# A change to a kernel

A Trainium2 kernel in Tile for eight cores. Each change is traced through the code before it is run; then its result is given, and at the end why.

## The inputs

From the reference program:

~~~python
D_MODEL = 2048
BATCH = 1
SEQ = 256
DEPTH = 2
ATTN_WIDTH = D_MODEL // 2
DIFF_HEAD_DIM = 64
DIFF_HEADS = ATTN_WIDTH // (2 * DIFF_HEAD_DIM)
S5_WIDTH = D_MODEL // 2
S5_GROUP = 16
S5_GROUPS = S5_WIDTH // S5_GROUP
S5_STATE = 64
IN_WIDTH = 3 * ATTN_WIDTH + S5_WIDTH
MIX_WIDTH = ATTN_WIDTH + S5_WIDTH
Q_BLOCK = 128
RWKV_HEAD = 64
RWKV_HEADS = D_MODEL // RWKV_HEAD
DECAY_LORA = 96
AAA_LORA = 96
GATE_LORA = 256
D_FF = -(-8 * D_MODEL // (3 * 256)) * 256
N_EVEN = (DEPTH + 1) // 2
N_ODD = DEPTH // 2
RMS_EPS = 1e-6
GN_EPS = 64e-5
F32 = jnp.float32
kernel_name = "hybrid_diffattn_s5_rwkv7_sandwich"
~~~

The reference program's inputs, by name, type and shape, before any split over the cores:

~~~text
x: bfloat16 [1, 256, 2048]
norm_gains: bfloat16 [2, 4, 2048]
ev_w_in: bfloat16 [1, 2048, 4096]
ev_lambda_qk: bfloat16 [1, 4, 64]
ev_attn_subln: bfloat16 [1, 128]
ev_s5_lambda_re: bfloat16 [1, 64, 64]
ev_s5_lambda_im: bfloat16 [1, 64, 64]
ev_s5_log_dt: bfloat16 [1, 64]
ev_s5_b_re: bfloat16 [1, 64, 64, 16]
ev_s5_b_im: bfloat16 [1, 64, 64, 16]
ev_s5_c_re: bfloat16 [1, 64, 16, 64]
ev_s5_c_im: bfloat16 [1, 64, 16, 64]
ev_s5_d: bfloat16 [1, 64, 16]
ev_s5_w_glu: bfloat16 [1, 1024, 1024]
ev_w_out: bfloat16 [1, 2048, 2048]
od_mu: bfloat16 [1, 6, 2048]
od_w_r: bfloat16 [1, 2048, 2048]
od_w_k: bfloat16 [1, 2048, 2048]
od_w_v: bfloat16 [1, 2048, 2048]
od_w0: bfloat16 [1, 2048]
od_w1: bfloat16 [1, 2048, 96]
od_w2: bfloat16 [1, 96, 2048]
od_a0: bfloat16 [1, 2048]
od_a1: bfloat16 [1, 2048, 96]
od_a2: bfloat16 [1, 96, 2048]
od_g1: bfloat16 [1, 2048, 256]
od_g2: bfloat16 [1, 256, 2048]
od_k_k: bfloat16 [1, 2048]
od_k_a: bfloat16 [1, 2048]
od_r_k: bfloat16 [1, 32, 64]
od_ln_w: bfloat16 [1, 2048]
od_ln_b: bfloat16 [1, 2048]
od_w_o: bfloat16 [1, 2048, 2048]
ffn_w_gate: bfloat16 [2, 2048, 5632]
ffn_w_up: bfloat16 [2, 2048, 5632]
ffn_w_down: bfloat16 [2, 5632, 2048]
~~~

## The kernel

This version passes the check below. Parts that the changes do not touch are left out, as marked.

~~~python
import math
import numpy as np
from concourse import mybir, bass
from concourse.kernels.custom_comms.mesh import tile_mesh_allgather_device, tile_mesh_alltoall_device
BF = mybir.dt.bfloat16
F32 = mybir.dt.float32
I32 = mybir.dt.int32
U16 = mybir.dt.uint16
ALU = mybir.AluOpType
AF = mybir.ActivationFunctionType
AX = mybir.AxisListType
G8 = [list(range(8))]
C8 = ("core_a", "core_b", "hbm")
NH = 2
TT = 32 // NH
TP = TT + 1
D = 2048
NF = 16
DECAY = math.exp(-0.5)
CEN = DECAY * 64.0
MAGIC = 12582912.0
def input_shard_spec():
# ... lines 23 to 50 left out
def kernel(tc, ins, outs):
    nc = tc.nc
    V, S, P, T, SY = nc.vector, nc.scalar, nc.gpsimd, nc.tensor, nc.sync
    out = outs[0]
    LNEXP = "natural_log_exp_and_others"
# ... lines 56 to 61 left out
    cp = cp_cm.__enter__()
    mx_cm = tc.sbuf_pool(name="mx", bufs=1)
    mx = mx_cm.__enter__()
    def pst(shape, dt=F32):
        t = ps.tile([128, 512], F32, tag="ps", name="ps")
        v = t[:]
        if dt == BF:
            v = v.bitcast(BF)
        n = 1
        for s in shape[1:]:
            n *= s
        v = v[: shape[0], :n]
        if len(shape) == 3:
            v = v.rearrange("p (a b) -> p a b", a=shape[1])
        elif len(shape) == 4:
            v = v.rearrange("p (a b c) -> p a b c", a=shape[1], b=shape[2])
        return v
    def sb(shape, dt, name, pool=None, **kw):
        return (pool or wp).tile(shape, dt, name=name, **kw)
    def lastb(ap, n):
        return ap.unsqueeze(len(ap.shape)).to_broadcast([*ap.shape, n])
    def midb(ap, n, axis=1):
        shp = list(ap.shape)
        shp.insert(axis, n)
        return ap.unsqueeze(axis).to_broadcast(shp)
    table = [None]
    def tab(name):
        if table[0] != name:
            (S.preload_act_table_set if isinstance(name, str) else S.preload_act_table)(name)
            table[0] = name
    PEt, ACt, DVt, SPt = (getattr(mybir.EngineType, n) for n in ("PE", "Activation", "DVE", "SP"))
# ... lines 93 to 99 left out
    for n in range(2):
        (SY if n == 0 else S).dma_start(out=xt[:, n, :], in_=x[128 * n:128 * (n + 1), :])
    gmat = sb([128, 128], BF, "gmat")
    S.dma_start(out=gmat[:], in_=ins["norm_gains"].rearrange("l j (f p) -> (l j f) p", p=128))
# ... lines 104 to 139 left out
    SY.dma_start(out=xo34[TP:2 * TP, :], in_=x[bass.ds(pid_sp * 16 + 127, TP), :])
    w_glu = sb([128, 8, 128], BF, "w_glu", mx)
    SY.dma_start(out=w_glu[:], in_=ins["ev_s5_w_glu"][0].rearrange("(r p) c -> p r c", p=128))
    w_out = sb([128, 2, D], BF, "w_out", mx)
    for k in range(2):
        SY.dma_start(out=w_out[:, k, :], in_=ins["ev_w_out"][0][bass.ds(pid_sp * 128 + 1024 * k, 128), :])
    queued, gates = [], []
    def gate(ins):
        gates.append(ins)
    def load(out_, in_):
        d = SY.dma_start(out=out_, in_=in_)
        for dep in gates + queued[-2:-1]:
            tc.add_manual_dep(d.ins, dep.ins.name, mybir.DependencyInfo(mybir.DependencyClass.Sync, mybir.DependencyReason.DATA), reason="paced load")
        gates.clear()
        queued.append(d)
# ... lines 155 to 159 left out
    def load_gu(l, q, ks=(0, 1), ld=None):
        for k in ks:
            nm = ("ffn_w_gate", "ffn_w_up")[k]
            (ld or load)(gus[q][:, :, k, :], ins[nm][l, 512 * q:512 * (q + 1), :].rearrange("(f p) c -> p f c", p=128))
    def load_dn(l, q):
        for k in range(2):
            r0 = 256 * q + 128 * k
            n = min(128, 704 - r0)
            load(dns[q][:n, k, :], ins["ffn_w_down"][l, r0:r0 + n, :])
    def hold(t, src):
        P.tensor_copy(t, src)
# ... lines 171 to 186 left out
    for lv in range(7):
        b = 1 << lv
        base = 2 * b * (cc_ // b)
        lvs += [(pp_ >= base) & (pp_ < base + b), (pp_ >= base + b) & (pp_ < base + 2 * b)]
    lv_tab = nc.inline_tensor(np.concatenate(lvs, axis=1).astype(np.uint16), name="lv_tab")
    tt_ = np.arange(128)[None, :]
    tri_tab = nc.inline_tensor((np.concatenate([tt_ > pp_, tt_ >= pp_], axis=1) * 0x3F80).astype(np.uint16), name="tri_tab")
    lvm = sb([128, 7, 2, 64], U16, "lvm")
    m256 = sb([128, 2, 128], BF, "m256")
# ... lines 196 to 198 left out
    for q in range(3):
        load_gu(0, q, ld=lambda o, i: SY.dma_start(out=o, in_=i))
    tab(LNEXP)
    ident = sb([128, 128], BF, "ident")
    ones = sb([128, 128], BF, "ones")
# ... lines 204 to 206 left out
    V.memset(ones[:], 1.0)
    warmt = sb([128, 512], BF, "warmt", mx, tag="pe")
    V.memset(warmt[:], 0.0)
    V.memset(onesf[:], 1.0)
    V.memset(bones[:], 0.0)
# ... lines 212 to 227 left out
    V.tensor_copy(iotf[:], ioti[:])
    abias = sb([128, 2, 256], F32, "abias", mx, tag="abi2")
    distf = sb([128, 2, 256], F32, "distf", mx, tag="pe")
    V.tensor_copy(distf[:], disti[:])
    def rsqrt(o, i, scale, e):
        S.activation(o, i, AF.Ln, scale=scale, bias=eps[e][:])
        S.activation(o, o, AF.Exp, scale=-0.5)
    def sigmoid(o, e):
        S.activation(e, e, AF.Exp, scale=-1.0)
        S.activation(e, e, AF.Ln, bias=onesf[:e.shape[0], 0:1])
        S.activation(o, e, AF.Exp, scale=-1.0)
    def warm(n, src):
        p = pst([128, 512])
        for _ in range(n):
            T.matmul(p, lhsT=ones[:], rhs=src, start=True, stop=True)
    warm(8, warmt[:])
    gains = sb([128, 2, 4, NF], F32, "gains")
    ssq = sb([128, 2], F32, "ssq")
# ... lines 246 to 249 left out
    for n in range(2):
        S.activation(junk[:], xt[:, n, :], AF.Square, accum_out=ssq[:, n:n + 1])
    pq = []
    for q in range(4):
# ... lines 254 to 263 left out
        if q == 3:
            for k in range(4):
                f = 4 * q + k
                S.activation(xT[:, f, :], pq[q][:, k, :], AF.Copy, scale=gains[:, 0, 0, f:f + 1])
        else:
            V.tensor_tensor(xT[:, 4 * q:4 * q + 4, :], pq[q], lastb(gains[:, 0, 0, 4 * q:4 * q + 4], 256), op=ALU.mult)
    pv = sb([128, 24], F32, "pv")
# ... lines 271 to 278 left out
    rsqrt(rstd_p[:], ssq[:], 1.0 / D, "rms")
    S.activation(dts[:], pd_, AF.Exp)
    dgs = sb([128, 2, 128], F32, "dgs", mx, tag="jnk")
    for n in range(2):
        V.tensor_scalar(dgs[:, n, :], identf[:], rstd_p[:, n:n + 1], None, op0=ALU.mult)
    prb = pst([128, 256])
    for n in range(2):
        T.matmul(prb[:, 128 * n:128 * n + 128], lhsT=onesf[:], rhs=dgs[:, n, :], start=True, stop=True)
    def proj(j):
        p = pst([128, 256])
        for f in range(NF):
            T.matmul(p, lhsT=w_in[:, f, j, :], rhs=xT[:, f, :], start=(f == 0), stop=(f == NF - 1))
        return p
# ... lines 292 to 309 left out
    TWO_PI = 6.283185
    V.tensor_scalar_min(lr[:], pv[:, 0:4], -1e-4)
    V.tensor_mul(tmp4[:], lr[:], dts[:])
    S.activation(mag[:], tmp4[:], AF.Exp)
    lprod = sb([128, 2, 64], F32, "lprod")
    lsum = sb([128, 2], F32, "lsum")
    lexp = sb([128, 2], F32, "lexp")
    nlam = sb([128, 1], F32, "nlam")
    subl = sb([128, 1], F32, "subl")
    V.tensor_mul(phr[:], li, dts[:])
    V.tensor_scalar_mul(phr[:], phr[:], 1.0 / (2 * math.pi))
    V.tensor_scalar(rnd4[:], phr[:], MAGIC, -MAGIC, op0=ALU.add, op1=ALU.add)
    V.tensor_sub(phr[:], phr[:], rnd4[:])
    lq4 = lq[:].rearrange("p (a b) d -> p a b d", b=2)
    V.tensor_mul(lprod[:], lq4[:, :, 0, :], lq4[:, :, 1, :])
    V.reduce_sum(lsum[:], lprod[:], axis=AX.X)
    S.activation(lexp[:], lsum[:], AF.Exp)
    V.tensor_scalar_mul(subl[:], pv[:, 9:10], 0.8)
    V.tensor_mul(den[:], lr[:], lr[:])
    V.tensor_mul(t4d[:], li, li)
    V.tensor_add(den[:], den[:], t4d[:])
    V.reciprocal(den[:], den[:])
    for i in range(4):
        V.tensor_scalar(phs[:, i, :], iotf[:], phr[:, i:i + 1], None, op0=ALU.mult)
    V.tensor_scalar(phr_r[:], phs[:], MAGIC, -MAGIC, op0=ALU.add, op1=ALU.add)
    V.tensor_sub(phs[:], phs[:], phr_r[:])
    tab(AF.Sin)
    S.activation(cs4[:, 1, :], phr[:], AF.Sin, scale=TWO_PI)
    S.activation(ab4[:], phr[:], AF.Abs)
    S.activation(cs4[:, 0, :], ab4[:], AF.Sin, scale=-TWO_PI, bias=hpi[:])
    S.activation(phr_r[:], phs[:], AF.Abs)
    S.activation(tabs[:, 0], phr_r[:], AF.Sin, scale=-TWO_PI, bias=hpi[:])
    S.activation(tabs[:, 1], phs[:], AF.Sin, scale=TWO_PI)
    V.tensor_sub(nlam[:], lexp[:, 1:2], lexp[:, 0:1])
    V.tensor_scalar_add(nlam[:], nlam[:], -0.2)
# ... lines 345 to 361 left out
    BT = sb([128, 2, 4, 128], BF, "BT", mx)
    CT = sb([128, 3, 4, 128], BF, "CT", mx)
    for k in range(2):
# ... lines 365 to 370 left out
            T.transpose(p_[:, i, :], cd[:, 2 * i:2 * i + 2, :].rearrange("p a b -> p (a b)"), ident[:])
        if k == 0:
            S.copy(CT[:, 0], p_)
            S.activation(CT[:, 1], p_, AF.Copy, scale=-1.0)
        else:
            S.activation(CT[:, 2], p_, AF.Copy, scale=-1.0)
    V.tensor_scalar(abias[:], distf[:], slope[:], None, op0=ALU.mult)
    P.affine_select(out=abias[:], in_=abias[:], pattern=[[128, 2], [-1, 256]], compare_op=ALU.is_ge, fill=-1e30, base=0, channel_multiplier=1)
    for k in range(2):
        V.tensor_mul(bb[:, k], bsm[:, k], lastb(fre[:, 0], 16))
        V.tensor_mul(bt1[:], bsm[:, 1 - k], lastb(fre[:, 1], 16))
        V.tensor_tensor(bb[:, k], bb[:, k], bt1[:], op=ALU.add if k else ALU.subtract)
        b6 = bds[k][:].rearrange("p (i z) -> p i z", z=160)
        for hh in range(2):
            hp = slice(64 * hh, 64 * hh + 64)
            V.tensor_copy(b6[hp, :, 16 * hh:16 * hh + 16], bb[hp, k])
    pbt = []
    for k in range(2):
        p_ = pst([128, 4, 128], BF)
        for i in range(4):
            T.transpose(p_[:, i, :], bds[k][:, 128 * i:128 * i + 128], ident[:])
        pbt.append(p_)
    for k in range(2):
        S.copy(BT[:, k], pbt[k])
    V.tensor_mul(qT[:], pq_, rbc[:])
    zz = sb([128, 2, 4, 256], BF, "zz", mx, tag="phr")
    zin = sb([128, 2, 4, 256], BF, "zin", mx, tag="phs2")
    xc = sb([128, 4, 4, 256], BF, "xc", mx, tag="xtc")
    mts = {}
    def s5_rot(i):
        pb = pst([128, 2, 256])
        for k in range(2):
            T.matmul(pb[:, k, :], lhsT=BT[:, k, i, :], rhs=uT[:], start=True, stop=True)
        pbb = sb([128, 2, 256], BF, "pbb", mx, bufs=2)
        S.copy(pbb[:], pb)
        m = sb([128, 2, 2, 256], BF, "mrot", mx, bufs=2)
        V.tensor_tensor(m[:, 0], pbb[:], midb(tabs[:, 0, i, :], 2), op=ALU.mult)
        V.tensor_tensor(m[:, 1], pbb[:], midb(tabs[:, 1, i, :], 2), op=ALU.mult)
        P.tensor_tensor(zin[:, 0, i, :], m[:, 0, 0, :], m[:, 1, 1, :], op=ALU.add)
        P.tensor_tensor(zin[:, 1, i, :], m[:, 0, 1, :], m[:, 1, 0, :], op=ALU.subtract)
    def s5_scan(i):
        for k in range(2):
            V.tensor_tensor_scan(zz[:, k, i, :], mag[:, i:i + 1].to_broadcast([128, 256]), zin[:, k, i, :], 0.0, op0=ALU.mult, op1=ALU.add)
        V.tensor_tensor(xc[:, i, 0:2, :], zz[:, :, i, :], midb(tabs[:, 0, i, :], 2), op=ALU.mult)
        V.tensor_tensor(xc[:, i, 2:4, :], zz[:, :, i, :], midb(tabs[:, 1, i, :], 2), op=ALU.mult)
    def s5_out(i):
        for n, (cm, pr) in enumerate(((0, 0), (1, 3), (2, 2), (2, 1))):
            T.matmul(py, lhsT=CT[:, cm, i, :], rhs=xc[:, i, pr, :], start=(i == 0 and n == 0), stop=(i == 3 and n == 3))
    s5_rot(0)
    s5_rot(1)
    pk_ = proj(1)
    V.tensor_mul(kT[:], pk_, rbc[:])
    s5_scan(0)
    s5_rot(2)
    pva = []
    for n in range(2):
        p = pst([128, 128])
        for f in range(NF):
            T.matmul(p, lhsT=xT[:, f, 128 * n:128 * n + 128], rhs=w_in[:, f, 2, :], start=(f == 0), stop=(f == NF - 1))
        S.activation(va[:, n, :], p, AF.Copy, scale=rstd_p[:, n:n + 1])
    s5_scan(1)
    s5_rot(3)
    py = pst([128, 256])
    s5_out(0)
    s5_out(1)
    tab(AF.Gelu_apprx_tanh)
    xo = [sb([128, NF, TP], F32, f"xo{h}") for h in range(NH)]
    pxo = pst([128, NF, 2 * TP], BF)
    for f in range(NF):
        T.transpose(pxo[:, f, :], xo34[:, 128 * f:128 * f + 128], ident[:2 * TP, :2 * TP])
    for h in range(NH):
        S.copy(xo[h][:], pxo[:, :, TP * h:TP * h + TP])
    V.tensor_scalar(xo[0][:, :, 0], xo[0][:, :, 0], has[:], None, op0=ALU.mult)
    sc = sb([128, 2, 2, 256], F32, "sc", mx, tag="jnk")
    pe = sb([128, 2, 2, 256], BF, "pe", mx, tag="pe")
    psc = {}
    for t in range(2):
        kn = 128 * (t + 1)
        for j in range(2):
            p = pst([128, 256])
            T.matmul(p[:, :kn], lhsT=qT[64 * j:64 * j + 64, 128 * t:128 * t + 128], rhs=kT[64 * j:64 * j + 64, :kn], start=True, stop=True)
            psc[t, j] = p
    s5_scan(2)
    s5_out(2)
    s5_scan(3)
    s5_out(3)
    for t, j in ((0, 0), (0, 1)):
        kn = 128 * (t + 1)
        V.scalar_tensor_tensor(sc[:, t, j, :kn], psc[t, j][:, :kn], 0.125, abias[:, t, :kn], op0=ALU.mult, op1=ALU.add)
    ysum = sb([128, 256], F32, "ysum", mx, tag="ysum")
    V.scalar_tensor_tensor(ysum[:], uT[:], pv[:, 8:9], py, op0=ALU.mult, op1=ALU.add)
    yg = sb([128, 256], BF, "yg", mx)
    S.activation(yg[:], ysum[:], AF.Gelu_apprx_tanh)
    yall = sb([128, 8, 256], BF, "yall", mx, tag="xT")
    tile_mesh_allgather_device(tc, yall[:], yg[:], "R p f -> S p R f", replica_groups=G8)
    hold(gus[3][0:1, 0, :, 0], yall[0:1, 0, 0:2])
    load_gu(0, 3)
    load_dn(0, 0)
    tab("exp_and_others")
    mxv = sb([128, 2, 2], F32, "mxv", mx)
    sm = sb([128, 2, 2], F32, "sm", mx)
    rs = sb([128, 2, 2], F32, "rs", mx)
    pc = sb([128, 2, 256], BF, "pc", mx, tag="pc")
    pcT = sb([128, 3, 128], BF, "pcT", mx)
    for t in range(2):
        kn = 128 * (t + 1)
        if t:
            for j in range(2):
                V.scalar_tensor_tensor(sc[:, t, j, :kn], psc[t, j][:, :kn], 0.125, abias[:, t, :kn], op0=ALU.mult, op1=ALU.add)
        V.tensor_reduce(mxv[:, t, :], sc[:, t, :, :kn], axis=AX.X, op=ALU.max, negate=True)
        for j in range(2):
            S.activation(pe[:, t, j, :kn], sc[:, t, j, :kn], AF.Exp, bias=mxv[:, t, j:j + 1], accum_out=sm[:, t, j:j + 1])
    for t in range(2):
        kn = 128 * (t + 1)
        V.reciprocal(rs[:, t, :], sm[:, t, :])
        V.tensor_mul(rs[:, t, 1:2], rs[:, t, 1:2], nlam[:])
        V.tensor_scalar(pe[:, t, 1, :kn], pe[:, t, 1, :kn], rs[:, t, 1:2], None, op0=ALU.mult)
        V.scalar_tensor_tensor(pc[:, t, :kn], pe[:, t, 0, :kn], rs[:, t, 0:1], pe[:, t, 1, :kn], op0=ALU.mult, op1=ALU.add)
    pg = pst([128, 256])
    for r in range(8):
        T.matmul(pg, lhsT=w_glu[:, r, :], rhs=yall[:, r, :], start=(r == 0), stop=(r == 7))
    ppt = pst([128, 3, 128], BF)
    for n, (t, kb) in enumerate(((0, 0), (1, 0), (1, 1))):
        T.transpose(ppt[:, n, :], pc[:, t, 128 * kb:128 * kb + 128], ident[:])
    V.tensor_copy(pcT[:], ppt)
    pat = pst([128, 256])
    T.matmul(pat[:, 0:128], lhsT=va[:, 0, :], rhs=pcT[:, 0, :], start=True, stop=True)
    T.matmul(pat[:, 128:256], lhsT=va[:, 0, :], rhs=pcT[:, 1, :], start=True, stop=False)
    T.matmul(pat[:, 128:256], lhsT=va[:, 1, :], rhs=pcT[:, 2, :], start=False, stop=True)
    sg = sb([128, 256], F32, "sg", mx, tag="ysum")
    mixT = sb([128, 2, 256], BF, "mixT", mx)
    arp = sb([128, 256], F32, "arp", mx, tag="rbc")
    S.activation(sg[:], pg, AF.Tanh, scale=0.5)
    tab(LNEXP)
    asq = sb([128, 256], BF, "asq", mx)
    S.activation(asq[:], pat, AF.Square)
    pss = pst([128, 256])
    T.matmul(pss, lhsT=ones[:], rhs=asq[:], start=True, stop=True)
    rsqrt(arp[:], pss, 1.0 / 128, "sub")
    V.tensor_scalar(sg[:], sg[:], 0.5, 0.5, op0=ALU.mult, op1=ALU.add)
    V.tensor_mul(mixT[:, 1, :], sg[:], yg[:])
    V.scalar_tensor_tensor(mixT[:, 0, :], pat, subl[:], arp[:], op0=ALU.mult, op1=ALU.mult)
    mu = sb([128, 6, NF], F32, "mu")
    p_ = pst([128, 96], BF)
    T.transpose(p_, mumat[:], ident[:96, :96])
    for d0, s0, n in ((0, 1, 1), (1, 4, 2), (3, 2, 2), (5, 0, 1)):
        V.tensor_copy(mu[:, d0:d0 + n, :].rearrange("p j f -> p (j f)"), p_[:, NF * s0:NF * (s0 + n)])
    p_ = pst([128, 14], BF)
    T.transpose(p_, vecr[:], ident[:14, :14])
    V.tensor_copy(pv[:, 10:24], p_)
    def new_send(l, h):
        nt = TT if l else TP
        snd = sb([128, 8 * NF * TP], BF, f"snd{h}", cp, tag=f"snd{h}")[:, :8 * NF * nt].rearrange("p (s f t) -> p s f t", s=8, f=NF)
        if l == 0 and h == 0:
            P.memset(snd[:, 0, :, 0], 0.0)
        return snd
    def put(g, p, l, h, snds):
        cpy = S.copy if g % 2 else V.tensor_copy
        p4 = p.rearrange("p f (s t) -> p s f t", s=8)
        fs = slice(4 * g, 4 * g + 4)
        if l:
            cpy(snds[h][:, :, fs, :], p4)
            return
        cpy(snds[h][:, :, fs, 1:], p4)
        cpy(snds[h][:, 1:8, fs, 0], p4[:, 0:7, :, TT - 1])
        if h == 0:
            cpy(snds[1][:, 0, fs, 0], p[:, :, 127])
    def mix_out(w, rhs, l, h, snds):
        for g in range(4):
            p = pst([128, 4, 128])
            for q in range(4):
                f = 4 * g + q
                for k in range(2):
                    T.matmul(p[:, q, :], lhsT=w[:, k, 128 * f:128 * f + 128], rhs=rhs(k), start=(k == 0), stop=(k == 1))
            put(g, p, l, h, snds)
            yield
    hs = [None, None]
    hk, hvr, xms = [None] * 2, [None] * 2, [None] * 2
    def boundary(snd, h, l, j, wm=0):
        nt = TT if l else TP
        rcv = sb([128, 8 * NF * TP], BF, f"rcv{h}", cp, tag=f"rcv{h}")[:, :8 * NF * nt].rearrange("p (s f) -> p s f", s=8)
        tile_mesh_alltoall_device(tc, rcv, snd.rearrange("p s f t -> p s (f t)"), replica_groups=G8, stream=f"b{h}")
        if wm:
            warm(wm, snd[:, 6:8, :, 0:16].rearrange("p s f t -> p (s f) t"))
        yield
        tile = lambda nm, dt, n=nt: sb([128, NF * TP], dt, f"{nm}{h}", cp, tag=f"{nm}{h}")[:, :NF * n].rearrange("p (f t) -> p f t", f=NF)
        flat = lambda t: t.rearrange("p f t -> p (f t)")
        xv = xo[h][:, :, TP - nt:]
        pm = pst([128, NF, nt])
        sq = tile("sq", BF)
        mg = tile("mg", F32)
        def square_sum(sq, n):
            p = pst([128, n])
            for f in range(NF):
                T.matmul(p, lhsT=ones[:], rhs=sq[:, f, :], start=(f == 0), stop=(f == NF - 1))
            return p
        for q in range(8):
            m = T.matmul(flat(pm), lhsT=ident[:], rhs=rcv[:, q, :], start=(q == 0), stop=(q == 7))
            if q == 0:
                seen["rcv", h] = m
        S.activation(sq, pm, AF.Square)
        V.tensor_tensor(mg, pm, lastb(gains[:, l, j, :], nt), op=ALU.mult)
        yield
        ps1 = square_sum(sq, nt)
        r1 = sb([128, TP], F32, f"r1{h}", cp)
        tab(LNEXP)
        rsqrt(r1[:, :nt], ps1, 1.0 / D, "rms")
        V.tensor_tensor(mg, mg, midb(r1[:, :nt], NF), op=ALU.mult)
        V.tensor_add(xv, xv, mg)
        if l == 1 and j == 3:
            return
        ln, jn = (l, 2) if j == 1 else (l + 1, 0)
        n2 = TP if j == 3 else TT
        x2 = xo[h][:, :, TP - n2:]
        sq = tile("sq", BF, n2)
# ... lines 586 to 590 left out
        r2 = sb([128, TP], F32, f"r2{h}", cp)
        tab(LNEXP)
        rsqrt(r2[:, :n2], ps2, 1.0 / D, "rms")
        ho = tile("ho", BF, n2)
        V.tensor_tensor(ho, xg, midb(r2[:, :n2], NF), op=ALU.mult)
        ha = sb([128, 8, NF, TT], BF, f"ha{h}", cp, tag=f"ha{h}")
        if j == 3:
# ... lines 598 to 600 left out
            def mixes(a, b):
                V.tensor_tensor(xm[:, a:b], midb(xx[:], b - a), lastb(mu[:, a:b, :], TT), op=ALU.mult)
                V.tensor_tensor(xm[:, a:b], xm[:, a:b], midb(ho[:, :, 1:], b - a), op=ALU.add)
            yield
            mixes(0, 3)
# ... lines 606 to 612 left out
            mixes(4, 6)
            hv = sb([128, 8, 2, NF, TT], BF, f"hv{h}", rkp)
            tile_mesh_allgather_device(
                tc, hv[:].rearrange("p r a f t -> p r (a f t)"), xm[:, 4:6].rearrange("p a f t -> p (a f t)"), "R p f -> S p R f", replica_groups=G8, stream=f"v{h}")
            hvr[h] = hv
            return
        if wm:
            warm(wm, snd[:, 6:8, :, 0:16].rearrange("p s f t -> p (s f) t"))
        tile_mesh_allgather_device(
            tc, ha[:].rearrange("p r f t -> p r (f t)"), flat(ho), "R p f -> S p R f", replica_groups=G8, stream=f"b{h}")
        hs[h] = ha
    seen = {}
    def run(it, n=1):
        for _ in range(n):
            next(it, None)
    def ffn(l, h, snds):
        ha = hs[h]
        act = sb([128, 6, 128], BF, f"act{h}", cp, tag=f"act{h}")
        def cols(c0):
            p = pst([128, 128])
            for f in range(NF):
                m = T.matmul(p, lhsT=gus[f // 4][:, f % 4].rearrange("p a b -> p (a b)")[:, c0:c0 + 128], rhs=ha[:, :, f, :], start=(f == 0), stop=(f == NF - 1))
                if c0 == 640 and f == 0:
                    seen["ha", h] = m
            return p
        up = cols(640)
        def silu(o, g):
            e = sb([128, 128], F32, "ge", cp, bufs=2)[:g.shape[0]]
            V.tensor_scalar_max(e, g, -44.0)
            sigmoid(e, e)
            V.scalar_tensor_tensor(o, g, -44.0, e, op0=ALU.max, op1=ALU.mult)
        sit = sb([64, 128], BF, f"sit{h}", cp)
        tab(LNEXP)
        silu(sit[:], up[:64])
        V.memset(act[64:, 5, :], 0.0)
        yield
        for m in range(5):
            pg = cols(128 * m)
            si = sb([128, 128], BF, "si", cp, bufs=2)
            silu(si[:], pg)
            V.tensor_tensor(act[:64, m, :], up[64:], si[:64], op=ALU.mult)
            yield
            up = cols(768 + 128 * m)
            V.tensor_tensor(act[64:, m, :], up[:64], si[64:], op=ALU.mult)
            yield
        V.tensor_tensor(act[:64, 5, :], up[64:], sit[:], op=ALU.mult)
        for g in range(4):
            p = pst([128, 4, 128])
            for q in range(4):
                f = 4 * g + q
                for m in range(6):
                    T.matmul(p[:, q, :], lhsT=dns[m // 2][:, m % 2, 128 * f:128 * f + 128], rhs=act[:, m, :], start=(m == 0), stop=(m == 5))
            put(g, p, l, h, snds)
            yield
    def interleave(main, at):
        i = 0
        while True:
            if next(main, "end") == "end":
                break
            for fn in at.get(i, ()):
                fn()
            i += 1
    order.__exit__(None, None, None)
    order = tc.manual_schedule(engines={SPt})
    order.__enter__()
    warm(4, yall[:, 0:2, :].rearrange("p a b -> p (a b)"))
    bd_ = []
    snds = [new_send(0, h) for h in range(2)]
    for h in range(2):
        run(mix_out(w_out, lambda k: mixT[:, k, 128 * h:128 * h + 128], 0, h, snds), 5)
        b = boundary(snds[h], h, 0, 1, wm=10 if h else 0)
        run(b)
        bd_.append(b)
    mx_cm.__exit__(None, None, None)
    rkq_cm = tc.sbuf_pool(name="rkq", bufs=1)
    rkq = rkq_cm.__enter__()
    rkp_cm = tc.sbuf_pool(name="rkp", bufs=1)
    rkp = rkp_cm.__enter__()
    w_rkv = sb([128, NF, 3, 256], BF, "w_rkv", rkp)
    w_l1 = sb([128, NF, 448], BF, "w_l1", rkp, tag="w_l1")
    w_l2 = sb([128, 4, 256], BF, "w_l2", rkq)
    run(bd_[0])
    run(bd_[1])
    gate(seen["rcv", 1])
    load_dn(0, 1)
    for _ in range(2):
        run(bd_[0])
        run(bd_[1])
    NM = ("od_w_r", "od_w_k", "od_w_v")
    def load_rkv(j):
        for q in range(2):
            load(w_rkv[:, 8 * q:8 * q + 8, j, :], ins[NM[j]][0, 1024 * q:1024 * q + 1024, :].rearrange("(f p) c -> p f c", p=128))
    hw0 = sb([128, 2], F32, "hw0")
    ha0 = sb([128, 2], F32, "ha0")
    omka = sb([128, 2], F32, "omka")
    ncen = sb([128, 1], F32, "ncen")
    P.tensor_copy(hw0[:], pv[:, 10:12])
    P.tensor_copy(ha0[:], pv[:, 12:14])
    P.tensor_scalar(omka[:], pv[:, 16:18], -1.0, 1.0, op0=ALU.mult, op1=ALU.add)
    P.memset(ncen[:], -CEN)
    def load_a():
        gate(seen["ha", 0])
        load_dn(0, 2)
        load_rkv(1)
        load_rkv(2)
        load_rkv(0)
    snds = [new_send(0, h) for h in range(2)]
    interleave(ffn(0, 0, snds), {0: [load_a]})
    b0 = boundary(snds[0], 0, 0, 3)
    run(b0)
    def load_b():
        gate(seen["rcv", 0])
        for c0, c1, nm in ((0, 96, "od_w1"), (96, 192, "od_a1"), (192, 448, "od_g1")):
            load(w_l1[:, :, c0:c1], ins[nm][0].rearrange("(f p) c -> p f c", p=128))
        load(w_l2[:96, 0, :], ins["od_w2"][0])
        load(w_l2[:96, 1, :], ins["od_a2"][0])
        load(w_l2[:, 2:4, :], ins["od_g2"][0].rearrange("(k p) c -> p k c", p=128))
    fl3 = lambda t: t.rearrange("p a b -> p (a b)")
    rT = sb([128, 2, 256], BF, "rT", rkq)
    kTt = sb([128, 2, 256], BF, "kTt", rkq)
    vT = sb([128, 2, 256], BF, "vT", rkq)
    gT = sb([128, 2, 256], BF, "gT", rkq)
    eLC = sb([128, 2], F32, "eLC", rkq)
    kf = sb([128, 2, 256], BF, "kf", rkq)
    bk = sb([128, 2, 256], BF, "bk", rkq)
    arT = sb([128, 2, 2, 2, 128], BF, "arT", rkq)
    bnT = sb([128, 2, 256], BF, "bnT", rkq)
    ktT = sb([128, 2, 256], BF, "ktT", rkq)
    kbt = sb([128, 2, 2, 128], BF, "kbt", rkq)
    S1 = sb([128, 2, 64], BF, "S1", rkq)
    ychk = sb([128, 2, 128], F32, "ychk", rkq)
    grb = sb([128, 256], F32, "grb", rkq)
    tks = [slice(0, 128), slice(128, 256)]
    hall = [sb([128, 8, 4, TT], BF, f"hall{n}", rkq) for n in range(2)]
    hid = [sb([128, 4, TT], BF, f"hid{n}", rkp) for n in range(2)]
    for n in range(2):
        P.memset(hid[n][:], 0.0)
    pre, Ls, bons = [None] * 2, [None] * 2, [None] * 2
    def kvr_ops(i, dst, n, eng):
        p = pst([128, 2, 128])
        for ct in range(2):
            for f in range(NF):
                m = T.matmul(p[:, ct, :], lhsT=w_rkv[:, f, (1, 2, 0)[i], 128 * ct:128 * ct + 128], rhs=hvr[n][:, :, i - 1, f, :] if i else hk[n][:, :, f, :], start=(f == 0), stop=(f == NF - 1))
                if ct == 0 and f == 0:
                    seen[i, n] = m
                if ct == 1 and f == NF - 1:
                    eng(dst[:, :, tks[n]], p)
                yield
    def lora1(n):
# ... lines 762 to 769 left out
        V.memset(zc[:, 0], 0.0)
        V.tensor_scalar(zc[:96, 0], p[:96, 0], 2.0, -44.0, op0=ALU.mult, op1=ALU.max)
        V.tensor_scalar_max(zc[:, 1:3], p[:, 2:4], -44.0)
        tab(LNEXP)
        S.copy(hid[n][:96, 1, :], p[:96, 1])
        sigmoid(zc[:], zc[:])
        V.tensor_scalar(hid[n][:96, 0, :], zc[:96, 0], 2.0, -1.0, op0=ALU.mult, op1=ALU.add)
        V.tensor_copy(hid[n][:, 2:4, :], zc[:, 1:3])
        tile_mesh_allgather_device(tc, hall[n][:].rearrange("p r a t -> p r (a t)"), hid[n][:].rearrange("p a t -> p (a t)"), "R p f -> S p R f", replica_groups=G8, stream=f"l{n}")
    def lora2(n):
        pre[n] = sb([128, 8, 2, 128], BF, f"pre{n}", cp, tag=f"snd{n}")
        z = sb([128, 2, 2, 128], F32, f"z{n}", rkq, tag="z")
        pw = pst([128, 2, 2, 128])
        pg = pst([128, 2, 128])
        for k in range(2):
            for ct in range(2):
                m = T.matmul(pw[:, k, ct, :], lhsT=w_l2[:96, k, 128 * ct:128 * ct + 128], rhs=hall[n][:96, :, k, :], start=True, stop=True)
        seen["hall", n] = m
        for k in range(2):
            for ct in range(2):
                V.tensor_scalar(z[:, k, ct, :], pw[:, k, ct, :], (hw0, ha0)[k][:, ct:ct + 1], -44.0, op0=ALU.add, op1=ALU.max)
        tab(LNEXP)
        zf = z[:].rearrange("p k c t -> p (k c t)")
        S.activation(zf, zf, AF.Exp, scale=-1.0)
        S.activation(zf, zf, AF.Ln, bias=onesf[:, 0:1])
        S.activation(z[:, 0], z[:, 0], AF.Exp, scale=-1.0)
        S.activation(pre[n][:, 6], z[:, 1], AF.Exp, scale=-1.0)
        for ct in range(2):
            cs = slice(128 * ct, 128 * ct + 128)
            for k in range(2):
                T.matmul(pg[:, ct, :], lhsT=w_l2[:, 2 + k, cs], rhs=hall[n][:, :, 2 + k, :], start=(k == 0), stop=(k == 1))
        S.copy(gT[:, :, tks[n]], pg)
        return z[:, 0]
    def prep(n, lw):
        Em, Ep, Epp, ksq, kk, rkk, aa, kkr = [pre[n][:, i] for i in range(8)]
        tk = tks[n]
        L = sb([128, 2, 128], F32, f"L{n}", rkq, tag=f"L{n}")
# ... lines 807 to 811 left out
        p = pst([128, 256])
        T.matmul(p, lhsT=bones[:], rhs=fl3(ksq), start=True, stop=True)
        V.tensor_scalar(lw, lw, -DECAY, None, op0=ALU.mult)
        tab(LNEXP)
        yield
        for ct in range(2):
            V.tensor_tensor_scan(L[:, ct, :], onesf[:], lw[:, ct, :], CEN, op0=ALU.mult, op1=ALU.add)
        V.tensor_scalar_max(fl3(krs[:]), p, 1e-24)
        S.activation(Em, L[:], AF.Exp, scale=-1.0)
        S.activation(krs[:], krs[:], AF.Ln)
        S.activation(krs[:], krs[:], AF.Exp, scale=-0.5)
        V.tensor_sub(lw, L[:], lw)
        S.activation(Epp, lw, AF.Exp)
        yield
        for ct in range(2):
            V.tensor_scalar(kf[:, ct, tk], aa[:, ct, :], pv[:, 16 + ct:17 + ct], omka[:, ct:ct + 1], op0=ALU.mult, op1=ALU.add)
        V.tensor_mul(kf[:, :, tk], kf[:, :, tk], kTt[:, :, tk])
        V.tensor_mul(ktT[:, :, tk], kf[:, :, tk], Em)
# ... lines 830 to 833 left out
        V.tensor_tensor(arT[:, :, n, 0, :], kk, Epp, op=ALU.mult)
        S.activation(Ep, L[:], AF.Exp)
        if n == 0:
            S.activation(eLC[:], L[:, :, 127], AF.Exp, bias=ncen[:])
        yield
    rk1 = sb([128, 7168], BF, "rk1", rkp)
# ... lines 840 to 845 left out
    def even(t, lv):
        return t.rearrange("p a (g u c) -> p a g u c", u=2, c=1 << lv)[:, :, :, 0, :]
    def odd(t, lv):
        return t.rearrange("p a (g u c) -> p a g u c", u=2, c=1 << lv)[:, :, :, 1, :]
    def lmask(lv, tr, n):
        return midb(lvm[:, lv, 1 - tr, :].rearrange("p (g c) -> p g c", c=1 << lv), n)
    def pairs(a, big, n):
        for hh in range(2):
# ... lines 854 to 856 left out
            for ct in range(2):
                for k, lt in enumerate((bnT, ktT)):
                    T.matmul(p[:, ct, k, :], lhsT=lt[hp, ct, tks[n]], rhs=arT[hp, ct, n, a, :], start=True, stop=True)
            V.tensor_tensor(big[:, s:s + 2].rearrange("p s k t -> p (s k) t"), p.rearrange("p s k t -> p (s k) t"), midb(m256[:, a, :], 4), op=ALU.mult)
            if a == 0:
                p2 = pst([128, 2, 128])
                for ct in range(2):
                    T.matmul(p2[:, ct, :], lhsT=arT[hp, ct, n, 0, :], rhs=bnT[hp, ct, tks[n]], start=True, stop=True)
                V.copy_predicated(even(Tn[:, s:s + 2, :], 0), lmask(0, 0, 2), even(p2, 0))
            yield
        if a == 0:
            V.copy_predicated(odd(Tt[:, 4 * n:4 * n + 4, :], 0), lmask(0, 1, 4), odd(big[:, 4 * n:4 * n + 4, 0, :], 0))
    def dbl(n):
        g4 = slice(4 * n, 4 * n + 4)
        for lv in range(1, 7):
            p = pst([128, 4, 64])
            for q in range(4):
                s = 4 * n + q
                T.matmul(p[:, q, :], lhsT=bigA[:, s, 0, :], rhs=even(Tn[:, s:s + 1, :], lv)[:, 0], start=True, stop=True)
            S.copy(even(Xs[:, g4, :], lv), p.rearrange("p a (g c) -> p a g c", c=1 << lv))
            yield
            if lv < 6:
                pn = pst([128, 4, 64])
                for q in range(4):
                    s = 4 * n + q
                    T.matmul(pn[:, q, :], lhsT=Tt[:, s, :], rhs=even(Xs[:, s:s + 1, :], lv)[:, 0], start=True, stop=True)
            pt = pst([128, 4, 64])
            for q in range(4):
                s = 4 * n + q
                T.matmul(pt[:, q, :], lhsT=Xs[:, s, :], rhs=odd(Tt[:, s:s + 1, :], lv)[:, 0], start=True, stop=True)
            if lv < 6:
                V.copy_predicated(even(Tn[:, g4, :], lv), lmask(lv, 0, 4), pn.rearrange("p a (g c) -> p a g c", c=1 << lv))
# ... lines 889 to 907 left out
    def chunk_w(n):
        pw = [pst([128, 2, 64]) for _ in range(2)]
        for q, ct, hh, hp, vc in heads:
            T.matmul(pw[hh][:, ct, :], lhsT=bigA[:, 4 * n + q, 1, :], rhs=vts[n][:, vc:vc + 64], start=True, stop=(n == 0))
            if n == 1:
                T.matmul(pw[hh][:, ct, :], lhsT=arT[hp, ct, 1, 0, :], rhs=S1[hp, ct, :], start=False, stop=True)
        for hh in range(2):
            S.copy(Wts[n][:, 2 * hh:2 * hh + 2, :], pw[hh])
    def chunk_u(n):
        pu = pst([128, 4, 64])
        for q, ct, hh, hp, vc in heads:
            T.matmul(pu[:, q, :], lhsT=Tt[:, 4 * n + q, :], rhs=Wts[n][:, q, :], start=True, stop=True)
        S.copy(Uts[n], pu)
    def chunk_s():
        pS = pst([128, 2, 64])
        for q, ct, hh, hp, vc in heads:
            T.matmul(pS[hp, ct, :], lhsT=kbt[:, 0, ct, hp], rhs=vts[0][:, vc:vc + 64], start=True, stop=False)
            T.matmul(pS[hp, ct, :], lhsT=kbt[:, 1, ct, hp], rhs=Uts[0][:, q, :], start=False, stop=True)
        for ct in range(2):
            S.activation(S1[:, ct, :], pS[:, ct, :], AF.Copy, scale=eLC[:, ct:ct + 1])
    def read_part(n):
        V.tensor_tensor(arT[:, :, n, 1, :], rT[:, :, tks[n]], pre[n][:, 1], op=ALU.mult)
        for ct in range(2):
            V.scalar_tensor_tensor(pre[n][:, 5, ct, :], kf[:, ct, tks[n]], pv[:, 22 + ct:23 + ct], rT[:, ct, tks[n]], op0=ALU.mult, op1=ALU.mult)
        p = pst([128, 256])
        T.matmul(p, lhsT=bones[:], rhs=fl3(pre[n][:, 5]), start=True, stop=True)
        bon = sb([128, 2, 128], F32, f"bon{n}", rkq, tag=f"L{n}")
        bons[n] = bon
        V.tensor_mul(bon[:], p.rearrange("p (c t) -> p c t", c=2), vT[:, :, tks[n]])
        for ct in range(2):
            V.tensor_scalar(bon[:, ct, :], bon[:, ct, :], pv[:, 20 + ct:21 + ct], None, op0=ALU.add)
    def chunk_out(n):
        pY = [pst([128, 2, 128]) for _ in range(2)]
        for q, ct, hh, hp, vc in heads:
            s = 4 * n + q
            T.matmul(pY[hh][hp, ct, :], lhsT=vts[n][:, vc:vc + 64], rhs=bigR[:, s, 1, :], start=True, stop=False)
            if n == 1:
                T.matmul(pY[hh][hp, ct, :], lhsT=S1[hp, ct, :], rhs=arT[hp, ct, 1, 1, :], start=False, stop=False)
            T.matmul(pY[hh][hp, ct, :], lhsT=Uts[n][:, q, :], rhs=bigR[:, s, 0, :], start=False, stop=True)
        yc_ = sb([128, 768], BF, f"yc{n}", cp, tag=f"act{n}")
        yb = yc_[:, 0:256].rearrange("p (c t) -> p c t", c=2)
        ysq = yc_[:, 256:512].rearrange("p (c t) -> p c t", c=2)
        oT = yc_[:, 512:768].rearrange("p (c t) -> p c t", c=2)
        for hh in range(2):
            hp = slice(64 * hh, 64 * hh + 64)
            (V.tensor_copy if hh else S.copy)(yb[hp], pY[hh][hp])
        yield
        pm_ = pst([128, 256])
        T.matmul(pm_, lhsT=bones[:], rhs=fl3(yb), start=True, stop=True)
        V.scalar_tensor_tensor(fl3(ychk[:]), pm_, -1.0 / 64, fl3(yb), op0=ALU.mult, op1=ALU.add)
        S.activation(ysq, ychk[:], AF.Square)
        yield
        pv_ = pst([128, 256])
        T.matmul(pv_, lhsT=bones[:], rhs=fl3(ysq), start=True, stop=True)
        rsqrt(grb[:], pv_, 1.0 / 64, "gn")
        yield
        V.tensor_mul(fl3(ychk[:]), fl3(ychk[:]), grb[:])
        for ct in range(2):
            V.scalar_tensor_tensor(ychk[:, ct, :], ychk[:, ct, :], pv[:, 18 + ct:19 + ct], bons[n][:, ct, :], op0=ALU.mult, op1=ALU.add)
        V.tensor_tensor(oT, ychk[:], gT[:, :, tks[n]], op=ALU.mult)
        yield
# ... lines 969 to 978 left out
    def b0_mix():
        run(b0)
        l0.append(lora1(0))
    interleave(ffn(0, 1, snds), {
        2: [lambda: run(b0), load_b],
        4: [lambda: run(b0)],
# ... lines 985 to 990 left out
    })
    b1 = boundary(snds[1], 1, 0, 3)
    run(b1)
    l1 = []
    k1, v1, r1_ = (kvr_ops(i, dst, 1, eng) for i, dst, eng in ((0, kTt, S.copy), (1, vT, V.tensor_copy), (2, rT, S.copy)))
    pr = prep(0, lora2(0))
    run(k0, 32)
    run(b1)
    gate(seen["rcv", 1])
    load_gu(1, 1)
    run(pr)
    run(b1)
    run(pr)
    run(v0, 16)
    run(b1)
    run(pr)
    run(v0, 16)
    run(b1)
    l1.append(lora1(1))
    run(pr, 2)
    run(b1)
    run(pairs(0, bigA, 0), 3)
    token_major(0)
# ... lines 1014 to 1017 left out
    seq = [
        [lambda: run(l1[0])], [lambda: run(l1[0])], [lambda: run(l1[0])], [lambda: run(b1), lambda: run(r0, 16)],
        [lambda: run(r0, 16)], [], [lambda: run(k1, 16)], [lambda: run(k1, 16), lambda: read_part(0)],
        [lambda: run(pR)], [lambda: run(pR)], [w1], [lambda: run(pq_[0])],
# ... lines 1022 to 1025 left out
    chunk_u(0)
    pr = pq_[0]
    gate(seen[0, 1])
    rk2 = sb([128, 7168], BF, "rk2", rkp, tag="w_l1")
    w_o[0] = rk2[:, 0:4096].rearrange("p (k c) -> p k c", k=2)
    load(w_o[0], ins["od_w_o"][0].rearrange("(k p) c -> p k c", p=128))
    load_gu(1, 2)
    load_gu(1, 3)
    co = chunk_out(0)
    run(co)
    run(pr)
    run(v1, 16)
    run(co)
    run(pr)
    chunk_s()
    run(co)
    run(v1, 16)
    run(pr, 3)
    run(co)
    run(pairs(0, bigA, 1), 3)
    token_major(1)
    chunk_w(1)
    def send0():
        st_["b0"] = boundary(sends[0], 0, 1, 1)
        run(st_["b0"])
    st_ = {}
    pR1 = pairs(1, bigR, 1)
    seq = [
        [lambda: run(co, 2)], [lambda: run(co, 2), send0], [], [lambda: run(r1_, 16)],
        [], [lambda: run(r1_, 16)], [lambda: run(st_["b0"])], [lambda: read_part(1)],
        [lambda: run(st_["b0"])], [lambda: run(pR1)], [lambda: run(st_["b0"])], [lambda: run(pR1)],
    ]
    for fns, _ in zip(seq, dbl(1)):
        for fn in fns:
            fn()
    b0 = st_["b0"]
    chunk_u(1)
    co = chunk_out(1)
    run(co, 16)
    b1 = boundary(sends[1], 1, 1, 1)
    run(b1)
    def load_d():
        gate(seen["ha", 0])
        for q in range(3):
            load_dn(1, q)
    snds = [new_send(1, h) for h in range(2)]
    interleave(ffn(1, 0, snds), {0: [load_d], 3: [lambda: run(b1)], 5: [lambda: run(b1)], 7: [lambda: run(b1)]})
    b0 = boundary(snds[0], 0, 1, 3)
    run(b0)
    rkp_cm.__exit__(None, None, None)
    ou_cm = tc.sbuf_pool(name="ou", bufs=1)
    ou = ou_cm.__enter__()
    def emit(h):
        oall = sb([TT, 8, D], BF, f"oall{h}", ou, tag="oall")
        xb = sb([128, NF, TT], BF, f"xb{h}", ou)
        oh = sb([TT, D], BF, f"oh{h}", ou)
        V.tensor_copy(xb[:], xo[h][:, :, 1:])
        for q in range(2):
            p = pst([TT, 8, 128], BF)
            for k in range(8):
                T.transpose(p[:, k, :], xb[:, 8 * q + k, :], ident[:])
            (V.tensor_copy if q else S.copy)(oh[:, 1024 * q:1024 * q + 1024], p.rearrange("p a b -> p (a b)"))
        tile_mesh_allgather_device(tc, oall[:], oh[:], "R t c -> S t R c", replica_groups=G8)
        SY.dma_start(out=out[0, 128 * h:128 * h + 128, :].rearrange("(r t) c -> t r c", r=8), in_=oall[:])
    interleave(ffn(1, 1, snds), {3: [lambda: run(b0)], 5: [lambda: run(b0, 2)], 7: [lambda: emit(0)]})
    b1 = boundary(snds[1], 1, 1, 3, wm=10)
    run(b1, 4)
    emit(1)
    order.__exit__(None, None, None)
    for cm in (ou_cm, rkq_cm, cp_cm, ps_cm, wp_cm):
        cm.__exit__(None, None, None)
~~~

## The check

Each version is built for the chip and then run in the instruction-level simulator with its race detector on. The run must end, and the outputs must be finite and agree with the reference within bounds. A version can fail by a data race, a semaphore race, a deadlock, NaN or inf, wrong values, a read of memory that it has not written, or a refusal by the build. The simulator fills memory that was never written with NaN and refuses most reads of bytes that still belong to an earlier tile. Tile gives a tile its slot at its first write; tiles of one tag take their slots in the order in which the code first writes them, while other ready work may be reordered; a deadlock over slots is found when the kernel is built.

## Change 1, to the kernel above

~~~diff
--- before.py
+++ after.py
@@ -433,7 +433,7 @@
     py = pst([128, 256])
     s5_out(0)
     s5_out(1)
-    tab(AF.Gelu_apprx_tanh)
+    tab(LNEXP)
     xo = [sb([128, NF, TP], F32, f"xo{h}") for h in range(NH)]
     pxo = pst([128, NF, 2 * TP], BF)
     for f in range(NF):
@@ -450,13 +450,22 @@
             p = pst([128, 256])
             T.matmul(p[:, :kn], lhsT=qT[64 * j:64 * j + 64, 128 * t:128 * t + 128], rhs=kT[64 * j:64 * j + 64, :kn], start=True, stop=True)
             psc[t, j] = p
+    mxv = sb([128, 2, 2], F32, "mxv", mx)
+    sm = sb([128, 2, 2], F32, "sm", mx)
+    def scores(t):
+        kn = 128 * (t + 1)
+        for j in range(2):
+            V.scalar_tensor_tensor(sc[:, t, j, :kn], psc[t, j][:, :kn], 0.125, abias[:, t, :kn], op0=ALU.mult, op1=ALU.add)
+        V.tensor_reduce(mxv[:, t, :], sc[:, t, :, :kn], axis=AX.X, op=ALU.max, negate=True)
+        for j in range(2):
+            S.activation(pe[:, t, j, :kn], sc[:, t, j, :kn], AF.Exp, bias=mxv[:, t, j:j + 1], accum_out=sm[:, t, j:j + 1])
+    scores(1)
     s5_scan(2)
     s5_out(2)
+    scores(0)
+    tab(AF.Gelu_apprx_tanh)
     s5_scan(3)
     s5_out(3)
-    for t, j in ((0, 0), (0, 1)):
-        kn = 128 * (t + 1)
-        V.scalar_tensor_tensor(sc[:, t, j, :kn], psc[t, j][:, :kn], 0.125, abias[:, t, :kn], op0=ALU.mult, op1=ALU.add)
     ysum = sb([128, 256], F32, "ysum", mx, tag="ysum")
     V.scalar_tensor_tensor(ysum[:], uT[:], pv[:, 8:9], py, op0=ALU.mult, op1=ALU.add)
     yg = sb([128, 256], BF, "yg", mx)
@@ -466,29 +475,17 @@
     hold(gus[3][0:1, 0, :, 0], yall[0:1, 0, 0:2])
     load_gu(0, 3)
     load_dn(0, 0)
-    tab("exp_and_others")
-    mxv = sb([128, 2, 2], F32, "mxv", mx)
-    sm = sb([128, 2, 2], F32, "sm", mx)
+    tab(LNEXP)
     rs = sb([128, 2, 2], F32, "rs", mx)
     pc = sb([128, 2, 256], BF, "pc", mx, tag="pc")
     pcT = sb([128, 3, 128], BF, "pcT", mx)
-    for t in range(2):
-        kn = 128 * (t + 1)
-        if t:
-            for j in range(2):
-                V.scalar_tensor_tensor(sc[:, t, j, :kn], psc[t, j][:, :kn], 0.125, abias[:, t, :kn], op0=ALU.mult, op1=ALU.add)
-        V.tensor_reduce(mxv[:, t, :], sc[:, t, :, :kn], axis=AX.X, op=ALU.max, negate=True)
-        for j in range(2):
-            S.activation(pe[:, t, j, :kn], sc[:, t, j, :kn], AF.Exp, bias=mxv[:, t, j:j + 1], accum_out=sm[:, t, j:j + 1])
     for t in range(2):
         kn = 128 * (t + 1)
         V.reciprocal(rs[:, t, :], sm[:, t, :])
         V.tensor_mul(rs[:, t, 1:2], rs[:, t, 1:2], nlam[:])
         V.tensor_scalar(pe[:, t, 1, :kn], pe[:, t, 1, :kn], rs[:, t, 1:2], None, op0=ALU.mult)
         V.scalar_tensor_tensor(pc[:, t, :kn], pe[:, t, 0, :kn], rs[:, t, 0:1], pe[:, t, 1, :kn], op0=ALU.mult, op1=ALU.add)
-    pg = pst([128, 256])
-    for r in range(8):
-        T.matmul(pg, lhsT=w_glu[:, r, :], rhs=yall[:, r, :], start=(r == 0), stop=(r == 7))
+    warm(4, w_glu[:, 0:4, :].rearrange("p a b -> p (a b)"))
     ppt = pst([128, 3, 128], BF)
     for n, (t, kb) in enumerate(((0, 0), (1, 0), (1, 1))):
         T.transpose(ppt[:, n, :], pc[:, t, 128 * kb:128 * kb + 128], ident[:])
@@ -497,19 +494,22 @@
     T.matmul(pat[:, 0:128], lhsT=va[:, 0, :], rhs=pcT[:, 0, :], start=True, stop=True)
     T.matmul(pat[:, 128:256], lhsT=va[:, 0, :], rhs=pcT[:, 1, :], start=True, stop=False)
     T.matmul(pat[:, 128:256], lhsT=va[:, 1, :], rhs=pcT[:, 2, :], start=False, stop=True)
+    pg = pst([128, 256])
+    for r in range(8):
+        T.matmul(pg, lhsT=w_glu[:, r, :], rhs=yall[:, r, :], start=(r == 0), stop=(r == 7))
     sg = sb([128, 256], F32, "sg", mx, tag="ysum")
     mixT = sb([128, 2, 256], BF, "mixT", mx)
     arp = sb([128, 256], F32, "arp", mx, tag="rbc")
-    S.activation(sg[:], pg, AF.Tanh, scale=0.5)
     tab(LNEXP)
     asq = sb([128, 256], BF, "asq", mx)
     S.activation(asq[:], pat, AF.Square)
     pss = pst([128, 256])
     T.matmul(pss, lhsT=ones[:], rhs=asq[:], start=True, stop=True)
     rsqrt(arp[:], pss, 1.0 / 128, "sub")
-    V.tensor_scalar(sg[:], sg[:], 0.5, 0.5, op0=ALU.mult, op1=ALU.add)
+    V.tensor_scalar_max(sg[:], pg, -44.0)
+    sigmoid(sg[:], sg[:])
+    V.scalar_tensor_tensor(mixT[:, 0, :], pat, subl[:], arp[:], op0=ALU.mult, op1=ALU.mult)
     V.tensor_mul(mixT[:, 1, :], sg[:], yg[:])
-    V.scalar_tensor_tensor(mixT[:, 0, :], pat, subl[:], arp[:], op0=ALU.mult, op1=ALU.mult)
     mu = sb([128, 6, NF], F32, "mu")
     p_ = pst([128, 96], BF)
     T.transpose(p_, mumat[:], ident[:96, :96])
@@ -675,12 +675,11 @@
     order.__exit__(None, None, None)
     order = tc.manual_schedule(engines={SPt})
     order.__enter__()
-    warm(4, yall[:, 0:2, :].rearrange("p a b -> p (a b)"))
     bd_ = []
     snds = [new_send(0, h) for h in range(2)]
     for h in range(2):
         run(mix_out(w_out, lambda k: mixT[:, k, 128 * h:128 * h + 128], 0, h, snds), 5)
-        b = boundary(snds[h], h, 0, 1, wm=10 if h else 0)
+        b = boundary(snds[h], h, 0, 1, wm=0)
         run(b)
         bd_.append(b)
     mx_cm.__exit__(None, None, None)
@@ -1088,7 +1087,7 @@
         tile_mesh_allgather_device(tc, oall[:], oh[:], "R t c -> S t R c", replica_groups=G8)
         SY.dma_start(out=out[0, 128 * h:128 * h + 128, :].rearrange("(r t) c -> t r c", r=8), in_=oall[:])
     interleave(ffn(1, 1, snds), {3: [lambda: run(b0)], 5: [lambda: run(b0, 2)], 7: [lambda: emit(0)]})
-    b1 = boundary(snds[1], 1, 1, 3, wm=10)
+    b1 = boundary(snds[1], 1, 1, 3, wm=4)
     run(b1, 4)
     emit(1)
     order.__exit__(None, None, None)
~~~

### Trace

**Step 1. Hunks in order.**
- H1: `tab(AF.Gelu_apprx_tanh)` becomes `tab(LNEXP)` ahead of the `xo` copies. It touches the ACT table state.
- H2: `mxv` and `sm` are allocated earlier. `scores(t)` is new, called as `scores(1)` before `s5_scan(2)` and `scores(0)` after `s5_out(2)`. The Gelu table load comes after that, and the old `(0, 0), (0, 1)` loop goes. It touches `sc` (tag `jnk`), `pe` (tag `pe`), `psc` banks and `abias`.
- H3: the `exp_and_others` load becomes LNEXP, and the old score loop is deleted. The `pg` matmuls leave, and `warm(4, w_glu...)` takes one `ps` tile.
- H4: `pg` comes after `pat`. Tanh and the affine become a clamp plus `sigmoid` in place on `sg` (tag `ysum`), and the two `mixT` writes swap.
- H5: `warm(4, yall...)` is removed, and `wm` is 0 for both first boundaries.
- H6: the last boundary has `wm=4` instead of 10.

**Step 2. Does every score element still get computed once?**
The old code did `t=0` scores early, and `t=1` scores plus both reduces and exps late. The new `scores(1)` has `kn=256`. For j=0 and j=1 it writes `sc[:, 1, j, :256]` from `psc[1, j][:, :256]` and `abias[:, 1, :256]`. It reduces over `sc[:, 1, :, :256]` into `mxv[:, 1, :]` of shape [128, 2], then writes `pe[:, 1, j, :256]` and `sm[:, 1, j]`. `scores(0)` does the same with `kn=128`.

The later loop reads `sm[:, t, :]` and `pe[:, t, ., :kn]`, exactly those extents. `pc[:, 0, 128:]` is not written, and the transposes read only (0,0), (1,0) and (1,1). No unwritten byte is read.

**Step 3. Are the inputs of `scores(1)` ready?**
`psc[t, j]` is written by the loop just above the definition. `abias` is written by `V.tensor_scalar(abias[:], distf[:], ...)` and `P.affine_select(out=abias[:], ...)`, well before. `sc` and `pe` are declared before the psc loop. Pool to DVE and PE to DVE are tracked dependencies, so Tile places the waits. The early names `mxv` and `sm` are not redefined later, because H3 deletes the second allocation.

**Step 4. Do the tags `jnk` and `pe` have another holder that now overlaps?**
`jnk` was held by `dgs`, last read by the `prb` matmuls. `pe` was held by `warmt` and then `distf`, and `distf` is last read by the abias multiply. Both reads precede the new first writes. Between the `sc`/`pe` declarations and their old first writes there is no other tile of either tag. Moving the first write up therefore crosses no holder. The sizes are unchanged, so there is no SBUF growth.

**Step 5. Can the in-order engines now wait in a circle?**
PE order is: `s5_out(0)`, `s5_out(1)`, the `pxo` transposes, four psc matmuls, `s5_out(2)`, `s5_out(3)`.
DVE order is: the `xo[0]` scale, `scores(1)` muls and reduce, `s5_scan(2)`, `scores(0)`, `s5_scan(3)`, `ysum`.
ACT order is: the `xo` copies, exps for t=1, exps for t=0, the Gelu load, the gelu.

DVE `scores(1)` waits for psc, which PE issues before `s5_out(2)`. The psc matmuls need `qT` and `kT`, which DVE wrote earlier. `s5_out(2)` waits for `xc` of i=2, which DVE writes after `scores(1)`. ACT exps wait for the DVE reduce, and no DVE item in this window waits for those exps. `zin` of i=2 and i=3 comes from `s5_rot`, already issued. Every edge runs forward, so there is no circle.

**Step 6. PSUM slots.**
Live tiles at the psc loop are py, pxo and four psc, as before. No `pst` falls between psc and `scores`. `scores` frees psc tiles earlier than the old loop did, and py is freed by `ysum` as before.

Afterwards come the warm tile, ppt, pat, pg and pss. The warm tile has matmul accessors only, so it is releasable once they finish. ppt frees after `V.tensor_copy(pcT[:], ppt)`, pg after the clamp, pss after the `Ln`, and pat after `mixT[:, 0]`. That is at most five at once, below the earlier peak of six. It closes.

**Step 7. Is the py accumulation disturbed by reads in between?**
py starts at i=0, n=0 and stops at i=3, n=3. `pst` takes a whole [128, 512] fp32 tile, which is one 2 KiB bank. The Trainium skill's PSUM page says a first matmul clears bits only over its own bank and quadrants, so the psc starts cannot clear py. `scores` reads the psc banks, never py.

**Step 8. Activation tables.**
After Sin, `tab(LNEXP)` loads the set with exp and ln. The `xo` copies and four exps run under it. Then Gelu is loaded, and the only ACT use before the next `tab` is the `yg` gelu. Then LNEXP is loaded again, and the later `tab(LNEXP)` is a no-op by `table[0] != name`. Under it run Square, Ln and Exp. The Trainium skill's ScalarE page says one set holds both exp and ln and that copy is filler in every set. Square already ran after `tab(LNEXP)` on the same `asq` line. Tanh, which would have needed the old set, is gone.

**Step 9. Is the sigmoid the same number?**
Old: 0.5·tanh(x/2)+0.5, equal to sigmoid(x). New: x is clamped at −44, exp(−x) ≤ e^44 ≈ 1.3e19 is finite in fp32, then ln(1+e), then exp of its negative. At large positive x, exp gives 0, ln 1 = 0, and the result is 1.

In-place use is `sigmoid(sg[:], sg[:])`, with ACT ops in sequence on the same tile and tracked. The bias `onesf[:128, 0:1]` was memset to 1.0. The clamp reads one PSUM operand and writes fp32 SBUF, which is legal on DVE. Nothing overflows.

**Step 10. Does `sg` on tag `ysum` conflict?**
`ysum` is last read by the gelu into `yg`. `sg` is first written by the clamp, which needs `pg`, which needs `yall`, gathered from `yg`. The order follows from data. `arp` on `rbc` was last needed for `kT`.

**Step 11. The tail on PE, ACT and DVE.**
PE: warm, ppt, pat, pg, pss. ACT: Square(pat), rsqrt(pss), sigmoid. DVE: pcT copy, clamp(pg), `mixT[:, 0]`, `mixT[:, 1]`. pss waits for asq, which waits only for pat. The clamp waits for pg, and the sigmoid waits for the clamp and rsqrt. No cycle. The swapped `mixT` writes go to disjoint halves.

**Step 12. Warm changes.**
`w_glu[:, 0:4, :]` flattens to 512 columns of bf16, loaded by SY, and the output is one bank. Removing the `yall` and `snd` warms removes only readers with discarded results. `snd` reuse still waits for the all-to-all's tracked read, as it already did for h=0, where `wm` was 0. `wm=4` uses the same slice as `wm=10`. The unprinted part of `boundary` is not needed for this.

**Step 13. Weighing.**
No suspicion remained open. The riskiest new access is the early `scores(1)` writing `sc` and `pe` while the scan is in progress. It is closed by the previous holders' last reads in the `prb` matmuls and the abias multiply, with psc written just above. The forecast is that the version passes.

Verdict before the run: it passes the check (chance of passing: 88 in 100).

### Result

The version passed the check.

## Why change 1 passed

A near version deadlocked:

~~~text
concourse.bass_interp.DeadlockException: Deadlock detected!
Tile distf_223 (needed by I-224, InstTensorCopy from kernel.py::231) is waiting for a slot of tag 'pe' of pool 'mx' (bufs=1); all of that tag's slots are held by warmt_198.
Tile snd0_980 (needed by I-981, InstMemset from kernel.py::525) is waiting for a slot of tag 'snd0' (without tag= or offset=, a tile's tag is its name) of pool 'cp' (bufs=1); all of that tag's slots are held by snd0_713.
If the tiles on a line above must be live at the same time, raise bufs= for their tag or give some of them another tag.
[cut]
~~~

From that version to this one:

~~~diff
--- before.py
+++ after.py
@@ -486,5 +486,5 @@
         V.tensor_scalar(pe[:, t, 1, :kn], pe[:, t, 1, :kn], rs[:, t, 1:2], None, op0=ALU.mult)
         V.scalar_tensor_tensor(pc[:, t, :kn], pe[:, t, 0, :kn], rs[:, t, 0:1], pe[:, t, 1, :kn], op0=ALU.mult, op1=ALU.add)
-    warm(4, warmt[:])
+    warm(4, w_glu[:, 0:4, :].rearrange("p a b -> p (a b)"))
     ppt = pst([128, 3, 128], BF)
     for n, (t, kb) in enumerate(((0, 0), (1, 0), (1, 1))):
~~~

The easiest place to break was the operand of the new `warm(4, ...)` ahead of `ppt`. In the passing version it reads `w_glu`, which `sb([128, 8, 128], BF, "w_glu", mx)` gives its own tag, so no printed later tile of `mx` waits for its slot.

The near version differs only there: it read `warmt[:]`. `warmt` is declared with `tag="pe"`, and the message gives that tag one slot (`bufs=1`). The next holder is `distf`, first written by `V.tensor_copy(distf[:], disti[:])`. By the language's release rule, a tile's release depends on all its accessors, so the late matmuls would keep `warmt` in the slot until they ran.

The message names this: `distf_223` waits, and the slot is held by `warmt_198`. The rest of the cycle is likely. `abias` needs `distf`, `scores` needs `abias`, and earlier PE work such as `s5_out(2)` waits behind those DVE instructions, so the late warm cannot be reached. The waiting `snd0_980` is likely a consequence, and the message is cut there.

With `w_glu`, the printed last reader of `warmt` is `warm(8, warmt[:])`, which depends on nothing from `distf`. Tags `pe` and `jnk` then pass on in code order. The deadlock is found at build, so it yields no program for a chip.

The trace in hindsight. The outcome was reached without testing the riskiest edge: which tag the new warm's operand holds. Step 4 came closest. It says `pe` "was held by `warmt` and then `distf`", but tests only the last reads of `dgs` and `distf`, not that of `warmt`. Step 12 counts the 512 columns of `w_glu` (4 × 128, right) and one bank, but does not ask about its slot. Step 13 places the main risk in `scores(1)`; the near run points to the warm operand.

The passing run settles, for the simulator, the engine order of steps 5 and 11 and the PSUM slots of step 6, whose pool size stands in left-out lines.

To carry over. When a change adds a late read to keep an engine busy, check the tag of the tile it reads: with one slot, that read must not depend on work that needs the tag's next tile.
